# A change to a kernel

A Trainium2 kernel in Tile for eight cores. Each change is traced through the code before it is run; then its result is given, and at the end why.

## The inputs

From the reference program:

~~~python
D_MODEL = 1024
BATCH = 1
SEQ = 256
DEPTH = 2
CTX_LEN = 256
GRID_W = 64
HEAD_DIM = 64
ROPE_THETA = 10000.0
EPS = 1e-6
Q_BLOCK = 128
N_BRANCH = 4
BRANCH_WIDTH = 256
A_HEADS = 4
A_KV_HEADS = 2
B_HEADS = 4
B_Q_RANK = 256
B_KV_RANK = 128
B_NOPE = 64
B_ROPE = 32
B_V = 64
C_HEADS = 4
C_KV_HEADS = 2
WINDOW = 128
WIN_BLOCK = 128
POOL_WINDOWS = (2, 4, 8, 16)
POOL_GROUPS = 4
POOL_DIM = 64
D_FF = ((8 * D_MODEL + 3 * 256 - 1) // (3 * 256)) * 256
IN_SPLITS = (A_HEADS * HEAD_DIM, A_KV_HEADS * HEAD_DIM, A_KV_HEADS * HEAD_DIM,
             B_Q_RANK, B_KV_RANK, B_ROPE,
             C_HEADS * HEAD_DIM, C_KV_HEADS * HEAD_DIM, C_KV_HEADS * HEAD_DIM,
             POOL_GROUPS * POOL_DIM, N_BRANCH * D_MODEL)
D_IN = sum(IN_SPLITS)
kernel_name = 'hybrid_prefix_diffusion_block'
_drawn_inputs = setup_float32
def setup_float32(seed: int = 0) -> dict:
    key = jax.random.key(0)
    ks = iter(jax.random.split(key, 32))
    f32 = jnp.float32
    L = DEPTH
    def nrm(shape, fan_in):
        return jax.random.normal(next(ks), shape, f32) * fan_in ** -0.5
    def gain(shape, noise=0.02):
        return 1.0 + noise * jax.random.normal(next(ks), shape, f32)
    return {
        'x': jax.random.normal(next(ks), (BATCH, SEQ, D_MODEL), f32),
        'c': jax.random.normal(next(ks), (BATCH, D_MODEL), f32),
        'ctx': jax.random.normal(next(ks), (BATCH, CTX_LEN, D_MODEL), f32),
        'c_ctx': jax.random.normal(next(ks), (D_MODEL,), f32),
        'ada_w': nrm((L, D_MODEL, 6 * D_MODEL), D_MODEL),
        'ada_b': 0.02 * jax.random.normal(next(ks), (L, 6 * D_MODEL), f32),
        'mix_pre_g': gain((L, D_MODEL)),
        'mix_post_g': gain((L, D_MODEL)),
        'ffn_pre_g': gain((L, D_MODEL)),
        'ffn_post_g': gain((L, D_MODEL)),
        'w_in': nrm((L, D_MODEL, D_IN), D_MODEL),
        'a_qn_g': gain((L, HEAD_DIM)),
        'a_kn_g': gain((L, HEAD_DIM)),
        'b_qa_g': gain((L, B_Q_RANK)),
        'b_kva_g': gain((L, B_KV_RANK)),
        'b_w_qb': nrm((L, B_Q_RANK, B_HEADS * (B_NOPE + B_ROPE)), B_Q_RANK),
        'b_w_kvb': nrm((L, B_KV_RANK, B_HEADS * (B_NOPE + B_V)), B_KV_RANK),
        'c_sink': jax.random.normal(next(ks), (L, C_HEADS), f32),
        'd_w_pool': nrm((L, POOL_GROUPS, POOL_DIM, POOL_DIM), POOL_DIM),
        'd_scale': gain((L, POOL_GROUPS * POOL_DIM), 0.1),
        'w_branch': nrm((L, N_BRANCH, BRANCH_WIDTH, D_MODEL), BRANCH_WIDTH),
        'w_out': nrm((L, D_MODEL, D_MODEL), D_MODEL),
        'w_ffn1': nrm((L, D_MODEL, D_FF), D_MODEL),
        'w_ffn3': nrm((L, D_MODEL, D_FF), D_MODEL),
        'w_ffn2': nrm((L, D_FF, D_MODEL), D_FF),
    }
def setup_float32(seed=0):
    import zlib
    import numpy as np
    out = dict(_drawn_inputs(seed))
    spreads = {}
    factors = {'mix_pre_g': 3.89,
     'mix_post_g': 3.946,
     'ffn_pre_g': 3.545,
     'ffn_post_g': 4.506,
     'a_qn_g': 8.0,
     'a_kn_g': 8.0,
     'b_qa_g': 8.0,
     'b_kva_g': 8.0,
     'c_sink': 8.0}
    for name, (base, spread) in spreads.items():
        noise = np.random.default_rng([zlib.crc32(name.encode()), seed]).standard_normal(out[name].shape)
        drawn = base * np.exp(spread * noise) if base else spread * noise
        out[name] = jnp.asarray(drawn.astype(out[name].dtype))
    for name, factor in factors.items():
        out[name] = (out[name] * factor).astype(out[name].dtype)
    return out
def setup_inputs():
    return {k: jnp.asarray(v).astype(jnp.bfloat16) for k, v in setup_float32(0).items()}
~~~

## The kernel

This version passes the check below. Parts that the changes do not touch are left out, as marked.

~~~python
import numpy as np
import ml_dtypes
from concourse import mybir
import concourse.bass as bass
F32 = mybir.dt.float32
F16 = mybir.dt.float16
BF = mybir.dt.bfloat16
ALU = mybir.AluOpType
AF = mybir.ActivationFunctionType
AX = mybir.AxisListType
EPS = 1e-6
X, C = 0, 1
def input_shard_spec():
    ax = ("core_a", "core_b", "hbm")
    return {
        "ada_w": (None, ax, None),
        "w_ffn1": (None, None, ax),
        "w_ffn3": (None, None, ax),
        "w_ffn2": (None, ax, None),
    }
def _host_tables():
    pos = np.arange(256)
    row, col = pos // 64, pos % 64
    def rope(rot):
        n = rot // 4
        inv = 10000.0 ** (-np.arange(n) / n)
        ang = np.concatenate([row[:, None] * inv, col[:, None] * inv], -1)
        c, s = np.cos(ang), np.sin(ang)
        return np.concatenate([c, c], -1), np.concatenate([-s, s], -1)
# ... lines 30 to 34 left out
    for pid in range(8):
# ... lines 36 to 42 left out
        B = np.zeros((256, 256))
# ... lines 44 to 52 left out
def kernel(tc, ins, outs):
# ... lines 54 to 72 left out
    s_ = pid // 4
# ... lines 74 to 76 left out
    with es:
# ... lines 78 to 84 left out
        def wt(shape, dt, tag, bufs=1):
            return wp.tile(shape, dt, tag=tag, name=tag, bufs=bufs)
        def kt(shape, dt, tag, bufs=2):
            return kp.tile(shape, dt, tag=tag, name=tag, bufs=bufs)
        def ct(shape, dt, name):
            return cp.tile(shape, dt, name=name)
        def mm_ps(shape, dt=F32):
            return pmm.tile(shape, dt, tag="mm", name="mmps")
        def at_ps(shape, dt=F32):
            return pat.tile(shape, dt, tag="at", name="atps")
        def sm_ps(shape, dt=F32):
            return psm.tile(shape, dt, tag="sm", name="smps")
        bank = psm.tile([128, 512], F32, name="bank")
        wps = bank[:, 0:256]
        ms_i = [0]
        def warm(n):
            with fence(T):
                for _ in range(n):
                    tc.keep_in_program_order(T.matmul(wps, lhsT=idh2[:, 0:128], rhs=idh2[:], start=True, stop=True, skip_group_check=True))
        V, S, T, P = nc.vector, nc.scalar, nc.tensor, nc.gpsimd
# ... lines 105 to 107 left out
        SYNC = mybir.DependencyInfo(mybir.DependencyClass.Sync, mybir.DependencyReason.DATA)
# ... lines 109 to 115 left out
        @contextmanager
        def fence(*engs):
            with ExitStack() as st:
                for e in engs:
                    i = last_on(e)
                    if i is not None:
                        st.enter_context(tc.issue_after(i))
                yield
        NOSYNC = mybir.DependencyInfo(mybir.DependencyClass.NoSync, mybir.DependencyReason.DATA)
        @contextmanager
        def ordered(*engs):
            es_ = {e.engine for e in engs}
            n0 = len(nc.cur_bb.bb.instructions)
            yield
            prev = {}
            for i in list(nc.cur_bb.bb.instructions)[n0:]:
                if i.engine in es_:
                    if i.engine in prev:
                        tc.add_manual_dep(i, prev[i.engine].name, NOSYNC, reason="ordered")
                    prev[i.engine] = i
        def weave(a, b, lead):
            for _ in range(lead):
                next(a, None)
            live = [b, a]
            while live:
                for g in list(live):
                    if next(g, live) is live:
                        live.remove(g)
        def run(g):
            for _ in g:
                pass
        def hold(d, ins):
            tc.add_manual_dep(d.ins, ins.ins.name, SYNC)
            return d
        def rsq(dst, src, eps):
            p, n = dst.shape
            x = kp.tile([p, n], F32, tag=f"rsx{n}", name="rsx", bufs=2)
            t = kp.tile([p, n], F32, tag=f"rst{n}", name="rst", bufs=2)
            V.tensor_scalar(x[:], src, eps, None, ALU.add)
            V.tensor_scalar(dst.bitcast(I32), x[:].bitcast(I32), -0.5, float(0x5F1FFFF9), ALU.mult, ALU.add)
            for a, m in ((1.68191391, -0.703952253), (1.5, -0.5)):
                V.tensor_tensor(t[:], dst, dst, ALU.mult)
                V.scalar_tensor_tensor(t[:], t[:], m, x[:], ALU.mult, ALU.mult)
                V.scalar_tensor_tensor(dst, t[:], a, dst, ALU.add, ALU.mult)
        r_mA = rp.tile([128, 8, 32], F32, name="r_mA")
        r_sh = rp.tile([128, 2, 1344], F16, name="r_sh")
        r_mB = r_sh[:].rearrange("p a b -> p (a b)")[:, 0:2560].bitcast(F32).rearrange("p (a b) -> p a b", a=8)
        big = rp.tile([128, 4, 8, 256], F16, tag="big", name="big")
        r_h0 = [[big[:, 2 * i + p] for p in range(2)] for i in range(2)]
        r_h1 = [rp.tile([128, 8, 256], F16, name=f"r_h1{i}") for i in range(2)]
        zdt = [F32, F16]
        r_z1 = [[rp.tile([128, 2, 672], F32, name=f"r_z10{i}") for i in range(2)],
                [r_sh[:, i].rearrange("p (t c) -> p t c", t=2) for i in range(2)]]
        r_z2 = [[rp.tile([128, 2, 256], zdt[l], name=f"r_z2{l}{i}") for i in range(2)] for l in range(2)]
        sts = [(0, X), (0, C), (1, X)]
        r_o, r_g, r_h2, r_f = {}, {}, {}, {}
        def recv_tiles(l, st):
            k = (l, st)
            r_o[k] = rp.tile([128, 8, 64], F16, tag=f"r_o{st}", name=f"r_o{l}{st}")
            r_g[k] = rp.tile([128, 8, 128], F16, tag=f"r_g{st}", name=f"r_g{l}{st}")
            r_h2[k] = rp.tile([128, 8, 8, 32], F16, tag=f"r_h2{st}", name=f"r_h2{l}{st}")
            r_f[k] = rp.tile([128, 8, 256], F16, tag=f"r_f{st}", name=f"r_f{l}{st}")
            return [r_o[k], r_g[k], r_h2[k], r_f[k]]
        allr = [r_mA, r_sh, big, *r_h1, *r_z1[0], *[a for b in r_z2 for a in b],
                *recv_tiles(0, X), *recv_tiles(0, C)]
# ... lines 181 to 183 left out
        CC = [cc]
        def bcast(pairs, kind, pat):
            cc = CC[0]
            sem = cc.sems[sem_i[0]]
            sem_i[0] += 1
            tot = 0
            for o, i in pairs:
                tot += cc.remote_dma_broadcast_einops(o, i, remote_sem=sem, **{kind: pat})
            cc.wait_inc(sem, tot, acquire=[o for o, _ in pairs])
# ... lines 193 to 223 left out
        chain = []
        def bg(out, in_, after=None):
            d = dma(out=out, in_=in_)
            if after is not None:
                hold(d, after)
            if len(chain) >= 2:
                hold(d, chain[-2])
            chain.append(d)
            return d
        def load_wg(l, w, after=None):
            wi = ins["w_in"][l].rearrange("(k p) c -> p k c", p=128)
            w["wg"] = wt([128, 8, 512], BF, "wg")
            for q in range(2):
                bg(w["wg"][:, 4 * q:4 * q + 4, :], wi[:, 4 * q:4 * q + 4, bass.ds(pid * 512 + 1696, 512)], after)
# ... lines 238 to 258 left out
        def prep(l, w):
            zd = zdt[l]
            scf = ct([128, 4], F32, f"scf{l}")
            S.copy(scf[:, 0:2], sm["sc"][:, 2 * l:2 * l + 2])
            S.copy(scf[:, 2:3], sm["sc"][:, 4 + l:5 + l])
            S.copy(scf[:, 3:4], sm["sc"][:, 6 + l:7 + l])
            w["sink"] = scf[:, 3:4]
            w["sink8"] = ct([128, 1], F32, f"sks{l}")
            S.mul(w["sink8"][:], scf[:, 3:4], 8.0)
            w["wqf"] = ct([128, 2, 96], zd, f"wqf{l}")
            for k in range(2):
                S.activation(w["wqf"][:, k, :], sm["wqb"][:, l, k, :], AF.Copy, scale=scf[:, k:k + 1])
            w["wkf"] = ct([128, 128], zd, f"wkf{l}")
            S.activation(w["wkf"][:], sm["wkv"][:, l, :], AF.Copy, scale=scf[:, 2:3])
            g3 = ct([128, 3, 64], zd, f"g3{l}")
            S.copy(g3[:, 0, :], sm["gr"][:, l, 0:64])
            S.copy(g3[:, 1:3, :], sm["gr"][:, l, 64:128].unsqueeze(1).to_broadcast([128, 2, 64]))
            w["g3"] = g3
            cs = ct([128, 3, 2, 64], zd, f"cs{l}")
            sn = ct([128, 3, 2, 64], zd, f"sn{l}")
            pc64 = perf[:, 0:192].rearrange("p (a d) -> p a d", a=3)
            ps64 = perf[:, 192:384].rearrange("p (a d) -> p a d", a=3)
            V.tensor_tensor(cs[:, :, 0, :], pc64, g3[:], ALU.mult)
            S.copy(cs[:, :, 1, :], pc64)
            for a, b in ((0, 32), (32, 0)):
                V.tensor_tensor(sn[:, :, 0, a:a + 32], ps64[:, :, a:a + 32], g3[:, :, b:b + 32], ALU.mult)
            S.copy(sn[:, :, 1, :], ps64)
            w["cs"], w["sn"] = cs, sn
            if l == 0:
                w["cs32"] = perf[:, 384:480].rearrange("p (a d) -> p a d", a=3)
                w["sn32"] = perf[:, 480:576].rearrange("p (a d) -> p a d", a=3)
            else:
                p32 = ct([128, 2, 3, 32], F16, "p32")
                S.copy(p32[:].rearrange("p a b c -> p (a b c)"), perf[:, 384:576])
                w["cs32"], w["sn32"] = p32[:, 0], p32[:, 1]
            w["wpool"] = ct([64, 64], F16, f"wpool{l}")
            V.scalar_tensor_tensor(w["wpool"][:], sm["pw"][:, l, 0, :], 0.5, sm["pw"][:, l, 1, :], ALU.mult, ALU.mult)
        def load_rest(l, w):
            w["wb"] = wt([128, 2, 512], BF, "wb")
            b_ = pid // 2
            dh_ = pid % 2
            src = ins["w_branch"][l, bass.ds(b_, 1), :, bass.ds(dh_ * 512, 512)].rearrange("a (k p) c -> p (a k) c", p=128)
            bg(w["wb"][:], src)
            w["wo"] = wt([128, 8, 1024], BF, "wo")
            so = ins["w_out"][l].rearrange("(k p) c -> p k c", p=128)
            for q in range(8):
                bg(w["wo"][:, q, :], so[:, q, :])
            w13 = wt([128, 2, 8, 352], BF, "w13")
            w["w1"] = w13[:, 0]
            w["w3"] = w13[:, 1]
            s1 = ins["w_ffn1"][l].rearrange("(k p) c -> p k c", p=128)
            s3 = ins["w_ffn3"][l].rearrange("(k p) c -> p k c", p=128)
            for q in range(4):
                bg(w["w1"][:, 2 * q:2 * q + 2, :], s1[:, 2 * q:2 * q + 2, :])
                bg(w["w3"][:, 2 * q:2 * q + 2, :], s3[:, 2 * q:2 * q + 2, :])
            w["w2"] = wt([128, 3, 1024], BF, "w2")
            for q in range(2):
                bg(w["w2"][:, q, :], ins["w_ffn2"][l, 128 * q:128 * q + 128, :])
            bg(w["w2"][0:96, 2, :], ins["w_ffn2"][l, 256:352, :])
        W = [None, None]
# ... lines 319 to 335 left out
        def ada_mm(aw, lo, n, dst):
            ps = mm_ps([128, n, 2, 2])
            for i in range(n):
                T.matmul(ps[:, i].rearrange("p a b -> p (a b)"), lhsT=aw[:, (lo + i) * 128:(lo + i + 1) * 128],
                         rhs=shl[:].rearrange("p a b -> p (a b)"), start=True, stop=True)
            V.tensor_copy(dst, ps[:, :, 0, :])
            V.tensor_tensor(dst, dst, ps[:, :, 1, :], ALU.add)
        mA = ct([128, 16, 2], F32, "mA")
        ada_mm(ada[0], 0, 16, mA[:])
        bcast([(r_mA[:], mA[:].rearrange("p a b -> p (a b)"))], "repeat", "R p f -> S p R f")
        pcA = ct([128, 96], F32, "pcA")
        pcG = ct([128, 64], F32, "pcG")
        pp = at_ps([128, 160], BF)
        T.transpose(pp[:, 0:96], prA[:], idb[0:96, 0:96])
        T.transpose(pp[:, 96:160], prG[:], idb[0:64, 0:64])
        S.copy(pcA[:], pp[:, 0:96])
        S.copy(pcG[:], pp[:, 96:160])
        xf = kt([64, 1024], F32, "fs", 1)
        ss0 = ct([64, 1], F32, "ss0")
        S.activation(xf[:], xin[:], AF.Square, accum_out=ss0[:])
        rr0 = ct([64, 1], F32, "rr0")
        rsq(rr0[:], ss0[:], 1024 * EPS)
        V.tensor_scalar(rr0[:], rr0[:], 32.0, None, ALU.mult)
        V.tensor_scalar(xf[:], xin[:], rr0[:, 0:1], None, ALU.mult)
        xn = kt([128, 2, 8, 32], F32, "gs", 1)
        xall = ct([128, 8, 2, 32], F32, "xall")
        xps = mm_ps([128, 8, 64])
        for k in range(8):
            T.transpose(xps[:, k, :], xf[:, k * 128:(k + 1) * 128], idf[0:64, 0:64])
        for st in range(2):
            V.tensor_copy(xn[:, st], xps[:, :, st * 32:st * 32 + 32])
        xps = mm_ps([128, 8, 64], BF)
        for k in range(8):
            T.transpose(xps[:, k, :], xin[:, k * 128:(k + 1) * 128], idb[0:64, 0:64])
        S.copy(xall[:].rearrange("p k s t -> p (k s t)"), xps[:].rearrange("p k t -> p (k t)"))
        warm(20)
        def mod_sum(dst, rbuf, l, lo, n, off):
            V.tensor_reduce(dst, rbuf[:, :, off:off + 2 * n].rearrange("p r f -> p f r"), AX.X, ALU.add)
            V.tensor_tensor(mods[l][:, lo:lo + n, :], mods[l][:, lo:lo + n, :],
                            pcA[:, 48 * l + lo:48 * l + lo + n].unsqueeze(2).to_broadcast([128, n, 2]), ALU.add)
        def fl(l, lo, n):
            return mods[l][:, lo:lo + n, :].rearrange("p a b -> p (a b)")
        mod_sum(fl(0, 0, 16), r_mA, 0, 0, 16, 0)
        par = [dict(), dict()]
        def mkpar(l, name, modi, gi, plus1):
            t = ct([128, 8, 2], F32, f"{name}{l}")
            g = pcG[:, 16 * gi + 8 * l:16 * gi + 8 * l + 8].unsqueeze(2).to_broadcast([128, 8, 2])
            m = mods[l][:, modi * 8:modi * 8 + 8, :]
            if plus1:
# ... lines 385 to 390 left out
        BOTH = (X, C)
        def xv(sts):
            return xall[:] if sts == BOTH else xall[:, :, sts, :]
        def bk(t, st):
            if st == BOTH:
                return t.unsqueeze(3).to_broadcast([128, 8, 2, 32])
            return t[:, :, st:st + 1].to_broadcast([128, 8, 32])
        for st in (C, X):
# ... lines 399 to 406 left out
        def mods_rest():
            mB = ct([128, 80, 2], F32, "mB")
            ada_mm(ada[0], 16, 32, mB[:, 0:32])
            ada_mm(ada[1], 0, 24, mB[:, 32:56])
            ada_mm(ada[1], 24, 24, mB[:, 56:80])
            bcast([(r_mB, mB[:].rearrange("p a b -> p (a b)"))], "repeat", "R p f -> S p R f")
        def mods_sum():
            mod_sum(fl(0, 16, 32), r_mB, 0, 16, 32, 0)
            mod_sum(fl(1, 0, 48), r_mB, 1, 0, 48, 64)
            mkpar(0, "ga1", 2, 1, False)
            mkpar(0, "a2", 4, 2, True)
            mkpar(0, "ga2", 5, 3, False)
            mkpar(1, "a1", 1, 0, True)
            mkpar(1, "ga1", 2, 1, False)
            mkpar(1, "a2", 4, 2, True)
            mkpar(1, "ga2", 5, 3, False)
        KV = {}
        def z_phase(l, st):
            w = W[l]["wz"]
            full = (l == 0 or st == X)
            npass = 2 if l == 0 else 1
            def hT(sl, p, k):
                return r_h0[st][p][:, k, sl] if l == 0 else r_h1[st][:, k, sl]
            zs1 = kt([128, 2, 84], zdt[l], f"zs1{l}")
            zs2 = kt([128, 2, 32], zdt[l], f"zs2{l}")
            for t in range(2):
                ps = mm_ps([128, 116])
                for p in range(npass):
                    for k in range(8):
                        T.matmul(ps[:], lhsT=hT(slice(128 * t, 128 * t + 128), p, k), rhs=w[:, k, 0:116],
                                 start=(p == 0 and k == 0), stop=(p == npass - 1 and k == 7))
                e1 = S.copy(zs1[:, t, :], ps[:, 0:84])
                e2 = V.tensor_copy(zs2[:, t, :], ps[:, 84:116])
            bcast([(r_z1[l][st][:, :, :], zs1[:]), (r_z2[l][st][:], zs2[:])], "repeat", "R p t c -> S p t (R c)")
            qk = kt([128, 3, 2, 64], zdt[l], f"qk{l}")
            ss = kt([128, 8], F32, "ss")
            u = None
            if full:
                junk = kt([128, 256], F32, "junk", 1)
                ps = mm_ps([128, 128])
                for p in range(npass):
                    for k in range(8):
                        T.matmul(ps[:], lhsT=hT(bass.ds(s_ * 128, 128), p, k), rhs=w[:, k, 180:308],
                                 start=(p == 0 and k == 0), stop=(p == npass - 1 and k == 7))
                S.copy(qk[:, 0].rearrange("p a d -> p (a d)"), ps[:])
                S.activation(junk[:, 0:64], ps[:, 0:64], AF.Square, scale=0.125, accum_out=ss[:, 0:1])
                u = kt([128, 2, 64], F16, "u")
                ps = mm_ps([128, 2, 64])
                for t in range(2):
                    for k in range(8):
                        T.matmul(ps[:, t, :], lhsT=hT(slice(128 * t, 128 * t + 128), 0, k), rhs=w[:, k, 116:180],
                                 start=(k == 0), stop=(k == 7))
                S.copy(u[:].rearrange("p a c -> p (a c)"), ps[:].rearrange("p a c -> p (a c)"))
            else:
                V.memset(ss[:, 0:4], 1.0)
            return dict(u=u, qk=qk, full=full, ss=ss, act=e1, dve=e2)
        def rope(out, t, cs, sn, tmp):
            h = t.shape[-1] // 2
            V.tensor_tensor(tmp[..., 0:h], t[..., h:2 * h], sn[..., 0:h], ALU.mult)
            V.tensor_tensor(tmp[..., h:2 * h], t[..., 0:h], sn[..., h:2 * h], ALU.mult)
            V.tensor_tensor(t, t, cs, ALU.mult)
            V.tensor_tensor(out, t, tmp, ALU.add)
        def post(l, st, z, f=()):
            f = dict(f)
            nop = lambda: None
            w = W[l]
            zd = zdt[l]
            ident = idf[:] if l == 0 else idh
            z1, z2 = r_z1[l][st], r_z2[l][st]
            full, qk, ss = z["full"], z["qk"], z["ss"]
            a0 = 0 if full else 1
            kA = z1[:, :, bass.ds(kv_ * 64, 64)]
            ps = at_ps([128, 4, 128], zd)
            if full:
                qb_raw = kt([128, 2, 128], zd, f"qbr{l}", 1)
                S.copy(qb_raw[:].rearrange("p a c -> p (a c)"), z1[:, bass.ds(s_, 1), 256:512].rearrange("p a c -> p (a c)"))
                for k in range(2):
                    T.transpose(ps[:, k, :], qb_raw[:, k, :], ident)
            for t in range(2):
                T.transpose(ps[:, 2 + t, :], z1[:, t, 512:640], ident)
            f.get(1, nop)()
            sq = kt([128, 2, 64], F32, "sq")
            V.scalar_tensor_tensor(sq[:], kA, 1.0 / 64, kA, ALU.mult, ALU.mult)
            V.tensor_reduce(ss[:, 1:3], sq[:], AX.X, ALU.add)
            junk = kt([128, 256], F32, "junk", 1)
            if full:
                S.activation(junk[:], z1[:, bass.ds(s_, 1), 256:512].rearrange("p a c -> p (a c)"), AF.Square, scale=1.0 / 16, accum_out=ss[:, 3:4])
            for t in range(2):
                S.activation(junk[:, 0:128], z1[:, t, 512:640], AF.Square, scale=float(128 ** -0.5), accum_out=ss[:, 4 + t:5 + t])
            i0 = 0 if full else 2
            latT = kt([128, 4, 128], zd, f"latT{l}", 1)
            S.copy(latT[:, i0:4].rearrange("p a b -> p (a b)"), ps[:, i0:4].rearrange("p a b -> p (a b)"))
            S.copy(qk[:, 1:3, 1, :], z2[:, :, bass.ds(kv_ * 64, 64)])
            rl = kt([128, 8], F32, "rl")
            rsq(rl[:, a0:6], ss[:, a0:6], EPS)
            V.tensor_tensor(qk[:, 1:3, 0, :], kA, rl[:, 1:3].unsqueeze(2).to_broadcast([128, 2, 64]), ALU.mult)
            if full:
                V.tensor_scalar(qk[:, 0, 0, :], qk[:, 0, 0, :], rl[:, 0:1], None, ALU.mult)
            if st == X:
                rt = kt([128, 3, 2, 64], zd, f"rt{l}", 1)
                rope(qk[:, a0:3], qk[:, a0:3], w["cs"][:, a0:3], w["sn"][:, a0:3], rt[:, a0:3])
            else:
                V.tensor_tensor(qk[:, a0:3, 0, :], qk[:, a0:3, 0, :], w["g3"][:, a0:3], ALU.mult)
            ps2 = at_ps([128, 512])
            if full:
                for k in range(2):
                    T.matmul(ps2[:, 0:96], lhsT=latT[:, k, :], rhs=w["wqf"][:, k, :], start=(k == 0), stop=(k == 1))
            for t in range(2):
                T.matmul(ps2[:, 128 + t * 128:256 + t * 128], lhsT=latT[:, 2 + t, :], rhs=w["wkf"][:], start=True, stop=True)
            f.get(2, nop)()
            ps = at_ps([128, 3, 128], zd)
            for i in range(a0, 3):
                T.transpose(ps[:, i, :], qk[:, i].rearrange("p a d -> p (a d)"), ident)
            qkT = kt([128, 3, 128], zd, f"qkT{l}", 2)
            S.copy(qkT[:, a0:3].rearrange("p a b -> p (a b)"), ps[:, a0:3].rearrange("p a b -> p (a b)"))
            f.get(3, nop)()
            qkb = kt([128, 3, 96], zd, f"qkb{l}")
            S.copy(qkb[:, 1:3, 64:96], z1[:, :, 640:672])
            psk = ps2[:, 128:384].rearrange("p (t c) -> p t c", t=2)
            rk = rl[:, 4:6].unsqueeze(2).to_broadcast([128, 2, 64])
            if full:
                V.tensor_scalar(qkb[:, 0, :], ps2[:, 0:96], rl[:, 3:4], None, ALU.mult)
            V.tensor_tensor(qkb[:, 1:3, 0:64], psk[:, :, 0:64], rk, ALU.mult)
            if st == X:
                rt = kt([128, 3, 32], zd, f"rt32{l}", 1)
                rope(qkb[:, a0:3, 64:96], qkb[:, a0:3, 64:96], w["cs32"][:, a0:3], w["sn32"][:, a0:3], rt[:, a0:3])
            vb = kt([128, 2, 64], F16, "vb", 3)
            V.tensor_tensor(vb[:], psk[:, :, 64:128], rk, ALU.mult)
            ps = at_ps([96, 3, 128], zd)
            for i in range(a0, 3):
                T.transpose(ps[:, i, :], qkb[:, i, :], ident)
            qkbT = kt([96, 3, 128], zd, f"qkbT{l}", 2)
            V.tensor_copy(qkbT[:, a0:3], ps[:, a0:3])
            f.get(4, nop)()
            if l == 0:
                vac = kt([128, 2, 2, 64], F16, "vac", 2)
                S.copy(vac[:, :, 0, :], z1[:, :, bass.ds(kv_ * 64 + 128, 64)])
                S.copy(vac[:, :, 1, :], z2[:, :, bass.ds(kv_ * 64 + 128, 64)])
                v = [[vac[:, t, i, :] for t in range(2)] for i in range(2)]
            else:
                v = [[r[:, t, bass.ds(kv_ * 64 + 128, 64)] for t in range(2)] for r in (z1, z2)]
            KV[(l, st)] = dict(qkT=qkT, qkbT=qkbT, v=[v[0], [vb[:, t, :] for t in range(2)], v[1]], u=z["u"])
        def attn(l, st, f=()):
            f = dict(f)
            nop = lambda: None
            w = W[l]
            me = KV[(l, st)]
            srcs = [KV[(l, C)]] + ([me] if st == X else [])
            nk = 2 * len(srcs)
            os_ = kt([128, 8, 64], F16, "os")
            S_, st_, pb_, pT_ = [], [], [], []
            for b in (0, 2, 1):
                ps = at_ps([128, nk * 128])
                S_.append((b, ps))
                for i, kvs in enumerate(srcs):
                    o = ps[:, i * 256:(i + 1) * 256]
                    if b == 1:
                        lh, rh = me["qkbT"][:, 0, :], kvs["qkbT"][:, 1:3, :]
                    else:
                        r0 = 0 if b == 0 else 64
                        lh, rh = me["qkT"][r0:r0 + 64, 0, :], kvs["qkT"][r0:r0 + 64, 1:3, :]
                    msk = (b == 2 and i == 1)
                    T.matmul(o, lhsT=lh, rhs=rh.rearrange("p a b -> p (a b)"), start=True, stop=not msk, skip_group_check=True)
                    if msk:
                        T.matmul(o, lhsT=idb, rhs=mask[:], start=False, stop=True, skip_group_check=True)
            dp = mm_ps([64, 128])
            for t in range(2):
                T.matmul(dp[:], lhsT=me["u"][:, t, :], rhs=band[:, t, :], start=(t == 0), stop=(t == 1))
            f.get(1, nop)()
            for b, ps in S_:
                sc = 96 ** -0.5 if b == 1 else 0.125
                stt = kt([128, 4], F32, "ast", 6)
                st_.append(stt)
                V.reduce_max(stt[:, 0:1], ps[:], axis=AX.X)
                if b == 2:
                    V.tensor_scalar(stt[:, 0:1], stt[:, 0:1], w["sink8"][:, 0:1], -sc, ALU.max, ALU.mult)
                else:
                    V.tensor_scalar(stt[:, 0:1], stt[:, 0:1], -sc, None, ALU.mult)
                pb = kt([128, 512], F16, "pb", 3)
                pb_.append(pb)
                S.activation(pb[:, 0:nk * 128], ps[:], AF.Exp, bias=stt[:, 0:1], scale=sc, accum_out=stt[:, 1:2])
                if b == 2:
                    S.activation(stt[:, 2:3], w["sink"], AF.Exp, bias=stt[:, 0:1])
            dT = kt([64, 128], F16, "dT")
            V.tensor_copy(dT[:], dp[:])
            po = at_ps([128, 4, 64])
            for n, (b, ps) in enumerate(S_):
                pt = mm_ps([128, nk, 128], F16)
                for i in range(nk):
                    T.transpose(pt[:, i, :], pb_[n][:, i * 128:(i + 1) * 128], idh)
                pT = kt([128, 4, 128], F16, "pT", 3)
                V.tensor_copy(pT[:, 0:nk], pt[:])
                pT_.append(pT)
                stt = st_[n]
                if b == 2:
                    V.tensor_tensor(stt[:, 1:2], stt[:, 1:2], stt[:, 2:3], ALU.add)
                V.reciprocal(stt[:, 3:4], stt[:, 1:2])
                f.get(2 + n, nop)()
            T.matmul(po[:, 3, :], lhsT=dT[:], rhs=w["wpool"][:], start=True, stop=True)
            V.tensor_copy(os_[:, 6:8, :], po[:, 3, :].unsqueeze(1).to_broadcast([128, 2, 64]))
            for n, (b, ps) in enumerate(S_):
                for i in range(nk):
                    T.matmul(po[:, b, :], lhsT=pT_[n][:, i, :], rhs=srcs[i // 2]["v"][b][i % 2], start=(i == 0), stop=(i == nk - 1))
                V.tensor_scalar(os_[:, 2 * b:2 * b + 2, :], po[:, b, :].unsqueeze(1).to_broadcast([128, 2, 64]), st_[n][:, 3:4], 0.5, ALU.mult, ALU.mult)
            bcast([(r_o[(l, st)][:], os_[:])], "rearrange", "R p S f -> S p R f")
        pf_act, pf_dve = [], []
        def gates(l, st, j, gt=None):
            wg = W[l]["wg"]
            if gt is None:
                gt = kt([128, 4, 256], F16, "gt")
            with fence(T):
                ps = mm_ps([128, 256])
                for k in range(8):
                    rh = r_h0[st][0][:, k, :] if l == 0 else r_h1[st][:, k, :]
                    T.matmul(ps[:], lhsT=wg[:, k, j * 128:(j + 1) * 128], rhs=rh, start=(k == 0), stop=(k == 7))
            S.activation(gt[:, j, :], ps[:], AF.Tanh, scale=0.5)
            return gt
        def merge(l, st, gt):
            wb = W[l]["wb"]
            ob = r_o[(l, st)]
            ps = at_ps([128, 2, 256], F16)
            for s in range(2):
                for ft in range(2):
                    T.transpose(ps[:, ft, s * 128:(s + 1) * 128],
                                ob[:, 4 * s + 2 * ft:4 * s + 2 * ft + 2, :].rearrange("p a b -> p (a b)"), idh)
            oT = kt([128, 2, 256], F16, "oT", 1)
            V.tensor_copy(oT[:], ps[:])
            gs = kt([128, 8, 4, 32], F16, "gs", 1)
            for jj in range(2):
                ps = mm_ps([128, 2, 256])
                for j2 in range(2):
                    j = jj * 2 + j2
                    for ft in range(2):
                        T.matmul(ps[:, j2, :], lhsT=wb[:, ft, j * 128:(j + 1) * 128], rhs=oT[:, ft, :], start=(ft == 0), stop=(ft == 1))
                for j2 in range(2):
                    j = jj * 2 + j2
                    V.scalar_tensor_tensor(gs[:, :, j, :], gt[:, j, :].rearrange("p (s t) -> p s t", s=8), 1.0,
                                           ps[:, j2, :].rearrange("p (s t) -> p s t", s=8), ALU.add, ALU.mult)
            bcast([(r_g[(l, st)][:], gs[:].rearrange("p s j t -> p s (j t)"))], "rearrange", "R p S f -> S p R f")
        def mean_r(src, out):
            n = 32
# ... lines 648 to 682 left out
        def nextn(l, st, a, shi, tokmajor=False):
# ... lines 684 to 698 left out
        def wout(l, st):
            wo = W[l]["wo"]
            g = kt([128, 8, 32], F16, "g", 2)
            gb = r_g[(l, st)]
            t1 = kt([128, 4, 128], F16, "t1g", 1)
            V.tensor_tensor(t1[:], gb[:, 0:4, :], gb[:, 4:8, :], ALU.add)
            yield
            gv = g[:].rearrange("p (d j) t -> p d (j t)", d=2)
            V.tensor_tensor(gv, t1[:, 0:2, :], t1[:, 2:4, :], ALU.add)
            yield
            ps = mm_ps([128, 8, 32])
            for m in range(8):
                for k in range(8):
                    T.matmul(ps[:, m, :], lhsT=wo[:, k, m * 128:(m + 1) * 128], rhs=g[:, k, :], start=(k == 0), stop=(k == 7))
            yield from upd(l, st, ps[:], "ga1")
            yield from nextn(l, st, "a2", 3)
# ... lines 715 to 730 left out
        def ffn_down(l, st, u):
# ... lines 732 to 741 left out
            for mm in range(4):
# ... lines 743 to 746 left out
                if mm % 2 == 0:
                    S.copy(o, i_)
                else:
                    V.tensor_copy(o, i_)
            bcast([(r_f[(l, st)][:], fs[:].rearrange("p s m t -> p s (m t)"))], "rearrange", "R p S f -> S p R f")
        def tail_sum(l, st):
            fb = r_f[(l, st)]
            ps = mm_ps([128, 8, 32])
            for r in range(8):
                T.matmul(ps[:].rearrange("p a b -> p (a b)"), lhsT=halfh, rhs=fb[:, r, :], start=(r == 0), stop=(r == 7))
            return ps
        def ffn_tail(l, st, ps):
            run(upd(l, st, ps[:], "ga2"))
            run(nextn(1, st, "a1", 0, True))
        zc = z_phase(0, C)
        zx = z_phase(0, X)
        load_wg(0, W[0], zx["act"])
        hold(dma(out=band[:], in_=d_band[bass.ds(pid, 1), :, :, :].rearrange("a p t c -> (a p) t c")), zx["act"])
        dma(out=mask[:], in_=d_mask[bass.ds(pid, 1), :, :].rearrange("a p c -> (a p) c"))
        for q in range(2):
            bg(ada[0][:, 2048 + 2048 * q:4096 + 2048 * q], ins["ada_w"][0, :, 2048 + 2048 * q:4096 + 2048 * q])
        ada[1] = wt([128, 6144], BF, "w13")
        for q in range(3):
            bg(ada[1][:, 2048 * q:2048 * q + 2048], ins["ada_w"][1, :, 2048 * q:2048 * q + 2048])
        with tc.issue_after(zc["act"].ins), tc.issue_after(zc["dve"].ins):
            prep(0, W[0])
        gt = {}
        def G(l, st, j):
            def go():
                gt[(l, st)] = gates(l, st, j, gt.get((l, st)))
            return go
        warm(12)
        post(0, C, zc, {1: lambda: warm(6), 2: lambda: warm(6), 4: G(0, C, 0)})
        post(0, X, zx, {1: G(0, C, 1), 2: G(0, C, 2), 4: G(0, C, 3)})
        load_rest(0, W[0])
        attn(0, C, {1: G(0, X, 0), 2: G(0, X, 1)})
        with fence(T, V, P):
            mods_rest()
        attn(0, X, {1: G(0, X, 2), 2: G(0, X, 3)})
        gc, gx = gt[(0, C)], gt[(0, X)]
        with fence(T, V):
            merge(0, C, gc)
        mods_sum()
        with fence(T, V):
            merge(0, X, gx)
        with ordered(T, V, S):
            weave(wout(0, C), wout(0, X), 6)
        W[1] = load_w(1)
# ... lines 795 to 798 left out
        load_rest(1, W[1])
        with fence(T):
            pc_ = tail_sum(0, C)
        with fence(T):
            ffn_down(0, X, ux)
        ffn_tail(0, C, pc_)
        with tc.issue_after(pf_act[0].ins), tc.issue_after(pf_dve[0].ins):
            prep(1, W[1])
        with fence(T):
            ffn_tail(0, X, tail_sum(0, X))
        with fence(T):
            zc = z_phase(1, C)
        zx = z_phase(1, X)
        G(1, X, 0)()
        post(1, C, zc, {4: G(1, X, 1)})
        post(1, X, zx, {2: G(1, X, 2)})
        ces.close()
        r_fb = rp.tile([32, 2, 8, 512], BF, tag="big", name="r_fin")
        r_fin = [r_fb[:, i] for i in range(2)]
        CC[0] = es.enter_context(tc.collective(replica_groups=G8, shared_outs=[a[:] for a in recv_tiles(1, X) + [r_fb]], sems=6))
        sem_i[0] = 0
        attn(1, X, {1: G(1, X, 3)})
        gx = gt[(1, X)]
        merge(1, X, gx)
        run(wout(1, X))
        ux = ffn_up(1, X)
        ffn_down(1, X, ux)
        fb = r_f[(1, X)]
        ps = mm_ps([128, 8, 32])
        for r in range(8):
            T.matmul(ps[:].rearrange("p a b -> p (a b)"), lhsT=halfh, rhs=fb[:, r, :], start=(r == 0), stop=(r == 7))
        o = []
        m = mean_r(ps[:], o)
        run(m)
        r = o[0]
        t = kt([128, 8, 32], F32, "upd")
# ... lines 835 to 837 left out
        for i in range(2):
            sl = slice(4 * i, 4 * i + 4)
            V.tensor_tensor(t[:, sl], t[:, sl], r[:, sl], ALU.mult)
            V.tensor_tensor(xb[:, sl], xall[:, sl, X, :], t[:, sl], ALU.add)
            ps = at_ps([32, 4, 128], BF)
            for k in range(4):
                T.transpose(ps[:, k, :], xb[:, 4 * i + k, :], idb)
# ... lines 845 to 848 left out
~~~

## The check

Each version is built for the chip and then run in the instruction-level simulator with its race detector on. The run must end, and the outputs must be finite and agree with the reference within bounds. A version can fail by a data race, a semaphore race, a deadlock, NaN or inf, wrong values, a read of memory that it has not written, or a refusal by the build. The simulator fills memory that was never written with NaN and refuses most reads of bytes that still belong to an earlier tile. Tile gives a tile its slot at its first write; tiles of one tag take their slots in the order in which the code first writes them, while other ready work may be reordered; a deadlock over slots is found when the kernel is built. The race detector takes semaphore waits and drains, with what follows from them, as order. Queue order serves between TensorE's matmuls and transposes, except in the row-tile case below; on another engine it does not order a compute instruction's write after an earlier compute instruction's read, whatever the distance. It also counts as data races, when nothing orders them, two engines on one PSUM bank and 32-partition quadrant, reads included; two matmuls from different row tiles of one tiling mode into one bank and quadrant; and two Pool instructions in which different Q7 cores both read or both write the same 16 partitions, the cores being counted from each operand's start partition. A wait on an engine's compute instruction covers its earlier compute instructions. Most reads of SBUF or PSUM bytes last written under another tensor's name are refused, padding included.

## Change 1, to the kernel above

~~~diff
--- before.py
+++ after.py
@@ -141,6 +141,18 @@
                 for g in list(live):
                     if next(g, live) is live:
                         live.remove(g)
+        def weave_all(*gl):
+            gl = list(gl)
+            r = 0
+            end = object()
+            while gl:
+                for it in list(gl):
+                    if r >= it[1] and next(it[0], end) is end:
+                        gl.remove(it)
+                r += 1
+        def seq(*gs):
+            for g in gs:
+                yield from g
         def run(g):
             for _ in g:
                 pass
@@ -152,11 +164,16 @@
             x = kp.tile([p, n], F32, tag=f"rsx{n}", name="rsx", bufs=2)
             t = kp.tile([p, n], F32, tag=f"rst{n}", name="rst", bufs=2)
             V.tensor_scalar(x[:], src, eps, None, ALU.add)
+            yield
             V.tensor_scalar(dst.bitcast(I32), x[:].bitcast(I32), -0.5, float(0x5F1FFFF9), ALU.mult, ALU.add)
+            yield
             for a, m in ((1.68191391, -0.703952253), (1.5, -0.5)):
                 V.tensor_tensor(t[:], dst, dst, ALU.mult)
+                yield
                 V.scalar_tensor_tensor(t[:], t[:], m, x[:], ALU.mult, ALU.mult)
+                yield
                 V.scalar_tensor_tensor(dst, t[:], a, dst, ALU.add, ALU.mult)
+                yield
         r_mA = rp.tile([128, 8, 32], F32, name="r_mA")
         r_sh = rp.tile([128, 2, 1344], F16, name="r_sh")
         r_mB = r_sh[:].rearrange("p a b -> p (a b)")[:, 0:2560].bitcast(F32).rearrange("p (a b) -> p a b", a=8)
@@ -354,7 +371,7 @@
         ss0 = ct([64, 1], F32, "ss0")
         S.activation(xf[:], xin[:], AF.Square, accum_out=ss0[:])
         rr0 = ct([64, 1], F32, "rr0")
-        rsq(rr0[:], ss0[:], 1024 * EPS)
+        run(rsq(rr0[:], ss0[:], 1024 * EPS))
         V.tensor_scalar(rr0[:], rr0[:], 32.0, None, ALU.mult)
         V.tensor_scalar(xf[:], xin[:], rr0[:, 0:1], None, ALU.mult)
         xn = kt([128, 2, 8, 32], F32, "gs", 1)
@@ -460,84 +477,94 @@
             else:
                 V.memset(ss[:, 0:4], 1.0)
             return dict(u=u, qk=qk, full=full, ss=ss, act=e1, dve=e2)
-        def rope(out, t, cs, sn, tmp):
+        def rope(t, cs, sn, tmp):
             h = t.shape[-1] // 2
             V.tensor_tensor(tmp[..., 0:h], t[..., h:2 * h], sn[..., 0:h], ALU.mult)
             V.tensor_tensor(tmp[..., h:2 * h], t[..., 0:h], sn[..., h:2 * h], ALU.mult)
+            yield
             V.tensor_tensor(t, t, cs, ALU.mult)
-            V.tensor_tensor(out, t, tmp, ALU.add)
-        def post(l, st, z, f=()):
-            f = dict(f)
-            nop = lambda: None
+            yield
+            V.tensor_tensor(t, t, tmp, ALU.add)
+            yield
+        def post(l, st, z):
             w = W[l]
             zd = zdt[l]
             ident = idf[:] if l == 0 else idh
             z1, z2 = r_z1[l][st], r_z2[l][st]
             full, qk, ss = z["full"], z["qk"], z["ss"]
             a0 = 0 if full else 1
+            i0 = 0 if full else 2
             kA = z1[:, :, bass.ds(kv_ * 64, 64)]
-            ps = at_ps([128, 4, 128], zd)
             if full:
                 qb_raw = kt([128, 2, 128], zd, f"qbr{l}", 1)
                 S.copy(qb_raw[:].rearrange("p a c -> p (a c)"), z1[:, bass.ds(s_, 1), 256:512].rearrange("p a c -> p (a c)"))
+            sq = kt([128, 2, 64], F32, "sq")
+            V.scalar_tensor_tensor(sq[:], kA, 1.0 / 64, kA, ALU.mult, ALU.mult)
+            ps = at_ps([128, 4, 128], zd)
+            for t in range(2):
+                T.transpose(ps[:, 2 + t, :], z1[:, t, 512:640], ident)
+            yield
+            V.tensor_reduce(ss[:, 1:3], sq[:], AX.X, ALU.add)
+            junk = kt([128, 256], F32, "junk", 1)
+            for t in range(2):
+                S.activation(junk[:, 0:128], z1[:, t, 512:640], AF.Square, scale=float(128 ** -0.5), accum_out=ss[:, 4 + t:5 + t])
+            if full:
+                S.activation(junk[:], qb_raw[:].rearrange("p a c -> p (a c)"), AF.Square, scale=1.0 / 16, accum_out=ss[:, 3:4])
                 for k in range(2):
                     T.transpose(ps[:, k, :], qb_raw[:, k, :], ident)
-            for t in range(2):
-                T.transpose(ps[:, 2 + t, :], z1[:, t, 512:640], ident)
-            f.get(1, nop)()
-            sq = kt([128, 2, 64], F32, "sq")
-            V.scalar_tensor_tensor(sq[:], kA, 1.0 / 64, kA, ALU.mult, ALU.mult)
-            V.tensor_reduce(ss[:, 1:3], sq[:], AX.X, ALU.add)
-            junk = kt([128, 256], F32, "junk", 1)
-            if full:
-                S.activation(junk[:], z1[:, bass.ds(s_, 1), 256:512].rearrange("p a c -> p (a c)"), AF.Square, scale=1.0 / 16, accum_out=ss[:, 3:4])
-            for t in range(2):
-                S.activation(junk[:, 0:128], z1[:, t, 512:640], AF.Square, scale=float(128 ** -0.5), accum_out=ss[:, 4 + t:5 + t])
-            i0 = 0 if full else 2
+            yield
             latT = kt([128, 4, 128], zd, f"latT{l}", 1)
             S.copy(latT[:, i0:4].rearrange("p a b -> p (a b)"), ps[:, i0:4].rearrange("p a b -> p (a b)"))
+            qkb = kt([128, 3, 96], zd, f"qkb{l}")
+            rl = kt([128, 8], F32, "rl")
+            rs = rsq(rl[:, a0:6], ss[:, a0:6], EPS)
+            next(rs)
+            yield
             S.copy(qk[:, 1:3, 1, :], z2[:, :, bass.ds(kv_ * 64, 64)])
-            rl = kt([128, 8], F32, "rl")
-            rsq(rl[:, a0:6], ss[:, a0:6], EPS)
-            V.tensor_tensor(qk[:, 1:3, 0, :], kA, rl[:, 1:3].unsqueeze(2).to_broadcast([128, 2, 64]), ALU.mult)
-            if full:
-                V.tensor_scalar(qk[:, 0, 0, :], qk[:, 0, 0, :], rl[:, 0:1], None, ALU.mult)
-            if st == X:
-                rt = kt([128, 3, 2, 64], zd, f"rt{l}", 1)
-                rope(qk[:, a0:3], qk[:, a0:3], w["cs"][:, a0:3], w["sn"][:, a0:3], rt[:, a0:3])
-            else:
-                V.tensor_tensor(qk[:, a0:3, 0, :], qk[:, a0:3, 0, :], w["g3"][:, a0:3], ALU.mult)
+            S.copy(qkb[:, 1:3, 64:96], z1[:, :, 640:672])
+            next(rs)
+            yield
             ps2 = at_ps([128, 512])
+            for t in range(2):
+                T.matmul(ps2[:, 128 + t * 128:256 + t * 128], lhsT=latT[:, 2 + t, :], rhs=w["wkf"][:], start=True, stop=True)
             if full:
                 for k in range(2):
                     T.matmul(ps2[:, 0:96], lhsT=latT[:, k, :], rhs=w["wqf"][:, k, :], start=(k == 0), stop=(k == 1))
-            for t in range(2):
-                T.matmul(ps2[:, 128 + t * 128:256 + t * 128], lhsT=latT[:, 2 + t, :], rhs=w["wkf"][:], start=True, stop=True)
-            f.get(2, nop)()
+            yield from rs
+            V.tensor_tensor(qk[:, 1:3, 0, :], kA, rl[:, 1:3].unsqueeze(2).to_broadcast([128, 2, 64]), ALU.mult)
+            yield
+            if full:
+                V.tensor_scalar(qk[:, 0, 0, :], qk[:, 0, 0, :], rl[:, 0:1], None, ALU.mult)
+                yield
+            psk = ps2[:, 128:384].rearrange("p (t c) -> p t c", t=2)
+            rk = rl[:, 4:6].unsqueeze(2).to_broadcast([128, 2, 64])
+            if st == X:
+                rt = kt([128, 3, 2, 64], zd, f"rt{l}", 1)
+                yield from rope(qk[:, a0:3], w["cs"][:, a0:3], w["sn"][:, a0:3], rt[:, a0:3])
+            else:
+                V.tensor_tensor(qk[:, a0:3, 0, :], qk[:, a0:3, 0, :], w["g3"][:, a0:3], ALU.mult)
+                yield
             ps = at_ps([128, 3, 128], zd)
             for i in range(a0, 3):
                 T.transpose(ps[:, i, :], qk[:, i].rearrange("p a d -> p (a d)"), ident)
+            if full:
+                V.tensor_scalar(qkb[:, 0, :], ps2[:, 0:96], rl[:, 3:4], None, ALU.mult)
+                yield
+            V.tensor_tensor(qkb[:, 1:3, 0:64], psk[:, :, 0:64], rk, ALU.mult)
             qkT = kt([128, 3, 128], zd, f"qkT{l}", 2)
             S.copy(qkT[:, a0:3].rearrange("p a b -> p (a b)"), ps[:, a0:3].rearrange("p a b -> p (a b)"))
-            f.get(3, nop)()
-            qkb = kt([128, 3, 96], zd, f"qkb{l}")
-            S.copy(qkb[:, 1:3, 64:96], z1[:, :, 640:672])
-            psk = ps2[:, 128:384].rearrange("p (t c) -> p t c", t=2)
-            rk = rl[:, 4:6].unsqueeze(2).to_broadcast([128, 2, 64])
-            if full:
-                V.tensor_scalar(qkb[:, 0, :], ps2[:, 0:96], rl[:, 3:4], None, ALU.mult)
-            V.tensor_tensor(qkb[:, 1:3, 0:64], psk[:, :, 0:64], rk, ALU.mult)
+            yield
             if st == X:
                 rt = kt([128, 3, 32], zd, f"rt32{l}", 1)
-                rope(qkb[:, a0:3, 64:96], qkb[:, a0:3, 64:96], w["cs32"][:, a0:3], w["sn32"][:, a0:3], rt[:, a0:3])
-            vb = kt([128, 2, 64], F16, "vb", 3)
-            V.tensor_tensor(vb[:], psk[:, :, 64:128], rk, ALU.mult)
+                yield from rope(qkb[:, a0:3, 64:96], w["cs32"][:, a0:3], w["sn32"][:, a0:3], rt[:, a0:3])
             ps = at_ps([96, 3, 128], zd)
             for i in range(a0, 3):
                 T.transpose(ps[:, i, :], qkb[:, i, :], ident)
+            vb = kt([128, 2, 64], F16, "vb", 3)
+            V.tensor_tensor(vb[:], psk[:, :, 64:128], rk, ALU.mult)
+            yield
             qkbT = kt([96, 3, 128], zd, f"qkbT{l}", 2)
             V.tensor_copy(qkbT[:, a0:3], ps[:, a0:3])
-            f.get(4, nop)()
             if l == 0:
                 vac = kt([128, 2, 2, 64], F16, "vac", 2)
                 S.copy(vac[:, :, 0, :], z1[:, :, bass.ds(kv_ * 64 + 128, 64)])
@@ -546,17 +573,20 @@
             else:
                 v = [[r[:, t, bass.ds(kv_ * 64 + 128, 64)] for t in range(2)] for r in (z1, z2)]
             KV[(l, st)] = dict(qkT=qkT, qkbT=qkbT, v=[v[0], [vb[:, t, :] for t in range(2)], v[1]], u=z["u"])
-        def attn(l, st, f=()):
-            f = dict(f)
-            nop = lambda: None
+            yield
+        def attn(l, st):
             w = W[l]
             me = KV[(l, st)]
             srcs = [KV[(l, C)]] + ([me] if st == X else [])
             nk = 2 * len(srcs)
             os_ = kt([128, 8, 64], F16, "os")
             S_, st_, pb_, pT_ = [], [], [], []
-            for b in (0, 2, 1):
-                ps = at_ps([128, nk * 128])
+            pair = mm_ps([128, 2, 256]) if st == C else None
+            for n, b in enumerate((0, 2, 1)):
+                if st == C:
+                    ps = pair[:, n, :] if n < 2 else mm_ps([128, 256])[:]
+                else:
+                    ps = at_ps([128, nk * 128])[:]
                 S_.append((b, ps))
                 for i, kvs in enumerate(srcs):
                     o = ps[:, i * 256:(i + 1) * 256]
@@ -569,24 +599,25 @@
                     T.matmul(o, lhsT=lh, rhs=rh.rearrange("p a b -> p (a b)"), start=True, stop=not msk, skip_group_check=True)
                     if msk:
                         T.matmul(o, lhsT=idb, rhs=mask[:], start=False, stop=True, skip_group_check=True)
+                yield
             dp = mm_ps([64, 128])
             for t in range(2):
                 T.matmul(dp[:], lhsT=me["u"][:, t, :], rhs=band[:, t, :], start=(t == 0), stop=(t == 1))
-            f.get(1, nop)()
             for b, ps in S_:
                 sc = 96 ** -0.5 if b == 1 else 0.125
                 stt = kt([128, 4], F32, "ast", 6)
                 st_.append(stt)
-                V.reduce_max(stt[:, 0:1], ps[:], axis=AX.X)
+                V.reduce_max(stt[:, 0:1], ps, axis=AX.X)
                 if b == 2:
                     V.tensor_scalar(stt[:, 0:1], stt[:, 0:1], w["sink8"][:, 0:1], -sc, ALU.max, ALU.mult)
                 else:
                     V.tensor_scalar(stt[:, 0:1], stt[:, 0:1], -sc, None, ALU.mult)
-                pb = kt([128, 512], F16, "pb", 3)
+                pb = kt([128, 512], F16, "pb", 4)
                 pb_.append(pb)
-                S.activation(pb[:, 0:nk * 128], ps[:], AF.Exp, bias=stt[:, 0:1], scale=sc, accum_out=stt[:, 1:2])
+                S.activation(pb[:, 0:nk * 128], ps, AF.Exp, bias=stt[:, 0:1], scale=sc, accum_out=stt[:, 1:2])
                 if b == 2:
                     S.activation(stt[:, 2:3], w["sink"], AF.Exp, bias=stt[:, 0:1])
+                yield
             dT = kt([64, 128], F16, "dT")
             V.tensor_copy(dT[:], dp[:])
             po = at_ps([128, 4, 64])
@@ -594,33 +625,38 @@
                 pt = mm_ps([128, nk, 128], F16)
                 for i in range(nk):
                     T.transpose(pt[:, i, :], pb_[n][:, i * 128:(i + 1) * 128], idh)
-                pT = kt([128, 4, 128], F16, "pT", 3)
+                if n == 0:
+                    T.matmul(po[:, 3, :], lhsT=dT[:], rhs=w["wpool"][:], start=True, stop=True)
+                pT = kt([128, 4, 128], F16, "pT", 4)
                 V.tensor_copy(pT[:, 0:nk], pt[:])
                 pT_.append(pT)
                 stt = st_[n]
                 if b == 2:
                     V.tensor_tensor(stt[:, 1:2], stt[:, 1:2], stt[:, 2:3], ALU.add)
                 V.reciprocal(stt[:, 3:4], stt[:, 1:2])
-                f.get(2 + n, nop)()
-            T.matmul(po[:, 3, :], lhsT=dT[:], rhs=w["wpool"][:], start=True, stop=True)
-            V.tensor_copy(os_[:, 6:8, :], po[:, 3, :].unsqueeze(1).to_broadcast([128, 2, 64]))
+                yield
+            S.copy(os_[:, 6:8, :], po[:, 3, :].unsqueeze(1).to_broadcast([128, 2, 64]))
             for n, (b, ps) in enumerate(S_):
                 for i in range(nk):
                     T.matmul(po[:, b, :], lhsT=pT_[n][:, i, :], rhs=srcs[i // 2]["v"][b][i % 2], start=(i == 0), stop=(i == nk - 1))
                 V.tensor_scalar(os_[:, 2 * b:2 * b + 2, :], po[:, b, :].unsqueeze(1).to_broadcast([128, 2, 64]), st_[n][:, 3:4], 0.5, ALU.mult, ALU.mult)
+                yield
             bcast([(r_o[(l, st)][:], os_[:])], "rearrange", "R p S f -> S p R f")
+            yield
         pf_act, pf_dve = [], []
-        def gates(l, st, j, gt=None):
+        gt = {}
+        def gates(l, st):
             wg = W[l]["wg"]
-            if gt is None:
-                gt = kt([128, 4, 256], F16, "gt")
-            with fence(T):
+            g = gt[(l, st)] = kt([128, 4, 256], F16, "gt")
+            for j in range(4):
                 ps = mm_ps([128, 256])
                 for k in range(8):
                     rh = r_h0[st][0][:, k, :] if l == 0 else r_h1[st][:, k, :]
                     T.matmul(ps[:], lhsT=wg[:, k, j * 128:(j + 1) * 128], rhs=rh, start=(k == 0), stop=(k == 7))
-            S.activation(gt[:, j, :], ps[:], AF.Tanh, scale=0.5)
-            return gt
+                    if k % 2 == 1 and k < 7:
+                        yield
+                S.activation(g[:, j, :], ps[:], AF.Tanh, scale=0.5)
+                yield
         def merge(l, st, gt):
             wb = W[l]["wb"]
             ob = r_o[(l, st)]
@@ -770,23 +806,20 @@
             bg(ada[1][:, 2048 * q:2048 * q + 2048], ins["ada_w"][1, :, 2048 * q:2048 * q + 2048])
         with tc.issue_after(zc["act"].ins), tc.issue_after(zc["dve"].ins):
             prep(0, W[0])
-        gt = {}
-        def G(l, st, j):
-            def go():
-                gt[(l, st)] = gates(l, st, j, gt.get((l, st)))
-            return go
         warm(12)
-        post(0, C, zc, {1: lambda: warm(6), 2: lambda: warm(6), 4: G(0, C, 0)})
-        post(0, X, zx, {1: G(0, C, 1), 2: G(0, C, 2), 4: G(0, C, 3)})
         load_rest(0, W[0])
-        attn(0, C, {1: G(0, X, 0), 2: G(0, X, 1)})
+        def late_attn(l, st):
+            yield from attn(l, st)
+        with ordered(T, V, S, P):
+            weave_all((seq(post(0, C, zc), late_attn(0, C)), 0), (seq(post(0, X, zx), late_attn(0, X)), 9),
+                      (seq(gates(0, C), gates(0, X)), 18))
         with fence(T, V, P):
             mods_rest()
-        attn(0, X, {1: G(0, X, 2), 2: G(0, X, 3)})
         gc, gx = gt[(0, C)], gt[(0, X)]
+        with fence(V):
+            mods_sum()
         with fence(T, V):
             merge(0, C, gc)
-        mods_sum()
         with fence(T, V):
             merge(0, X, gx)
         with ordered(T, V, S):
@@ -809,15 +842,15 @@
         with fence(T):
             zc = z_phase(1, C)
         zx = z_phase(1, X)
-        G(1, X, 0)()
-        post(1, C, zc, {4: G(1, X, 1)})
-        post(1, X, zx, {2: G(1, X, 2)})
+        with ordered(T, V, S, P):
+            weave_all((post(1, C, zc), 0), (post(1, X, zx), 9), (gates(1, X), 6))
         ces.close()
         r_fb = rp.tile([32, 2, 8, 512], BF, tag="big", name="r_fin")
         r_fin = [r_fb[:, i] for i in range(2)]
         CC[0] = es.enter_context(tc.collective(replica_groups=G8, shared_outs=[a[:] for a in recv_tiles(1, X) + [r_fb]], sems=6))
         sem_i[0] = 0
-        attn(1, X, {1: G(1, X, 3)})
+        with ordered(T, V, S, P):
+            run(attn(1, X))
         gx = gt[(1, X)]
         merge(1, X, gx)
         run(wout(1, X))
~~~

### Trace

1. The diff, in order.
 - `weave_all` and `seq` are new drivers for generators.
 - `rsq` becomes a generator of 8 yields; the `rr0` call is wrapped in `run`.
 - `rope` becomes a generator writing in place, with 3 yields.
 - `post` loses its callbacks and yields. It touches tags `at`, `qbr`, `latT`, `junk`, `rl`, `qkb`, `rt`, `vb`.
 - `attn` yields. For `st == C` the scores move from `at` tiles to `mm`: one `pair` [128,2,256] for branches 0 and 2, and one [128,256] for branch 1. `pb` and `pT` go from 3 to 4 buffers. The `wpool` matmul moves up, and one copy moves from V to S.
 - `gates` becomes a generator over four `j`.
 - The level-0 main sequence is woven inside `ordered(T, V, S, P)`; `mods_rest` follows both attentions, and `mods_sum` moves before the merges.
 - Level 1 is woven likewise; `attn(1, X)` runs inside `ordered`.

2. Rounds of the level-0 weave. C starts at 0, X at 9, gates at 18, visited in that order within a round. `post(0, C)`: r0 transposes; r1 squares; r2 `latT` and the first `rsq` op; r3 the second; r4 `ps2` matmuls with the third `rsq` op, through r9; r10 and r11 scale `qk`; r12 `g3`; r13 transposes of `qk`; r14 `qkT`; r15 transposes of `qkb`; r16 `qkbT` and `KV`. `attn(0, C)`: r17 branch 0, r18 branch 2, r19 branch 1, r20 to r22 softmax with `dp` at r20, r23 to r25 transposes, r26 to r28 values, r29 broadcast. X is 9 later, plus 2 from r23 on for its rope, so `attn(0, X)` begins at r31. `KV[(0, C)]` exists from r16, so its lookup at r31 succeeds.

3. Does `rsq` still run whole? `next(rs)` twice, then `yield from rs` takes the other six ops before `rl` is read at r10. `mean_r`, `upd` and `nextn` are left out or partly so, and whether one of them calls `rsq` cannot be seen; no verdict is taken from that.

4. One-buffer tags under fixed engine order: can an X tile wait for a C reader that is queued behind it? `qbr0`: C is read at r1 and X is written at r9. `latT0`: C is read by T at r4 and X is written at r11. `junk` is used only on S in order. `rt0` and `rt320` are used by X only. Every old reader precedes the new writer. `ast` has 6 for exactly 6 tiles; `pb` 4 has C's readers at r23 to r25 before X's writes from r34. No cycle here.

5. `at` slots. The old `attn(0, X)` wrote three score tiles before reading any, so there are at least 3. First writes: C `ps` r0, C `ps2` r4, X `ps` r9, C `qk` r13, X `ps2` r13, C `qkb` r15, C `po` r23, X `qk` r24, X `qkb` r29, X scores r31 to r33, X `po` r37. At r13 C's first tile (read r2) and X's first (read r11) are free. At r15 C's `qk` tile is free by the r14 S copy. At r29 `ps2` of X and `po` of C may still be held, and X's `qk` tile (read r25) frees one. At r33 the previous tiles are done. Three suffice.

6. `mm` slots. First writes: `pair` r17, gate 0 r18, branch 1 r19, `dp` r20, gate 1 r22, `pt` r23, r24, r25. With 3 slots `dp` waits for `pair`, whose last readers are the r21 `reduce_max` and Exp. On S the Exp at r21 is ahead of gate 0's Tanh, and on V nothing ahead of it needs T beyond r20. So it frees. `pt` at r23 takes branch 1's slot (Exp r22) or `dp`'s (`dT` r23). With only 2 slots, `dp` would need gate 0 finished, while gate 0's matmuls k4 to k7 stand behind `dp` on T: a cycle. The pool sizes stand in lines left out. `bank` and at least three `at` tiles leave room for 3 in eight banks, so a deadlock is not shown.

7. `pair` itself. It is [128, 2, 256] F32, 2048 bytes, exactly one PSUM bank. `ps = pair[:, n, :] if n < 2` puts branch 0 (n = 0) in columns 0 to 255 and branch 2 (n = 1) in columns 256 to 511 of that bank. The operands are
 `r0 = 0 if b == 0 else 64` and `me["qkT"][r0:r0 + 64, 0, :], kvs["qkT"][r0:r0 + 64, 1:3, :]`.
 Branch 0 contracts over partitions 0-63 and branch 2 over 64-127. Both have K = 64 and M = 128: the same tiling mode (64 rows, all columns), at row tiles 0 and 64. Both write all four quadrants of the one bank. Is anything but queue order between them?

8. T order around them: r17, C branch 0; r17, X is at its own round 8, an `rsq` op on V only; gates have not started. r18, C branch 2 comes first. The two matmuls are adjacent on T. `ordered` adds `NOSYNC` edges, which only fix the issue order. For a second write into one bank of one tile by TensorE, Tile leaves queue order alone. Could a semaphore wait of branch 2 cover branch 0 by consequence? Branch 2 reads `qkT`, written by S at r14, before branch 0; the slot was taken by branch 0. V and S touch nothing produced by the branch 0 matmul before the r20 `reduce_max`. No wait on T's progress lies between them.

9. The Trainium skill's PSUM page says different row tiles cannot access the same PSUM bank at the same time, and that two such TensorE writes into one bank and quadrant raise the collision or give wrong sums; the disjoint column halves do not help. The check counts exactly this as a data race, queue order not serving across row tiles.

10. Does the old code hold the same pattern? There each branch had its own `at_ps` tile, so branches 0 and 2 lay in different banks. Its mask matmul, `lhsT=idb` with K = 128, follows a K = 64 matmul in one bank, but in another tiling mode. In `po`, the `wpool` matmul has K = 64 at row 0 and the others K = 128: again different modes. So the pairing is the new element. `attn(1, X)` and `attn(0, X)` keep separate tiles.

11. Remaining places. `S.copy(os_[:, 6:8, :], po[...])` reads PSUM on ScalarE, which is legal; it shares a bank with T and V, and Tile serializes different engines on one bank. `junk` squaring now reads `qb_raw`, written by S at r0, the same values. `mods_sum` follows the `bcast` into `r_mB` in program order. The extra `pb` and `pT` buffers cost 1 KiB each per partition; the total cannot be formed. In level 1 C's `post` is not full, and `a0 = 1`, `i0 = 2` slices match as before.

12. Weighing: the build is expected to get past its slots if `mm` has 3, as the bank budget permits. Then every core that runs `attn(0, C)` meets two adjacent matmuls from row tiles 0 and 64 in one bank, on every schedule since `ordered` pins T. That is a certain data race; a build deadlock over `mm` is only possible. The forecast is a data race on `pair`.

Verdict before the run: it fails with a data race (chance of passing: 5 in 100).

### Result

The version failed with a data race.

~~~text
concourse.bass_interp.WorkerRaceCondition: Worker process crashed during simulation: 1 (exit code 1), 2 (exit code 1), 3 (exit code 1), 4 (exit code 1), 5 (exit code 1), 6 (exit code 1), 7 (exit code 1)
Worker 1 raised bass_rust.PsumBankConflict: PSUM bank conflict (core 0): PE WRITE(mmps_650) and the earlier PE WRITE(mmps_650) both use PSUM bank 3, partitions 0-31, and nothing orders them: the earlier instruction is PE instruction #403 and engine PE is only synchronized with PE instructions through #395. PSUM collision: two Tensor Engine matmuls from different row tiles (stationary operands at SBUF partitions 0 and 64, tiling mode 64x128) write the same PSUM bank quadrant (partitions 0-127 and 0-127) without ordering. The PE array runs different row tiles of one tiling mode concurrently; on  [cut]
Prior Instruction I-651 :  PE Matmult wait:S[Activation_88]>=41 out=[dt.float32@mmps_650_set:[[512, 128], [1, 256]]] in=[dt.float32@qkT0_633_set+128:[[384, 64], [1, 256]], dt.float32@qkT0_633_set:[[384, 64], [1, 128]]] start_tensor_calc=True stop_tensor_calc=True tile_size=(64, 128) tile_position=(0, 0)  layer=timed_kernel
Current Instruction I-653 :  PE Matmult out=[dt.float32@mmps_650_set+256:[[512, 128], [1, 256]]] in=[dt.float32@qkT0_633_set+24704:[[384, 64], [1, 256]], dt.float32@qkT0_633_set+24576:[[384, 64], [1, 128]]] start_tensor_calc=True stop_tensor_calc=True tile_size=(64, 128) tile_position=(64, 0)  update:S[PE_88]+=2 layer=timed_kernel
Prior Instruction Traceback:
File "kernel.py", line 814, in kernel
weave_all((seq(post(0, C, zc), late_attn(0, C)), 0), (seq(post(0, X, zx), late_attn(0, X)), 9),
File "kernel.py", line 150, in weave_all
if r >= it[1] and next(it[0], end) is end:
File "kernel.py", line 155, in seq
yield from g
~~~

## Trying a fix

Steps 7 to 9 found it. I-651 is branch 0 and I-653 branch 2, writing offsets 0 and +256 of mmps_650 in bank 3 from row tiles 0 and 64, mode 64x128; PE is synchronized only through #395, not #403. The two branches need different banks.

~~~diff
--- before.py
+++ after.py
@@ -585,5 +585,5 @@
             for n, b in enumerate((0, 2, 1)):
                 if st == C:
-                    ps = pair[:, n, :] if n < 2 else mm_ps([128, 256])[:]
+                    ps = pair[:, n - 1, :] if n > 0 else mm_ps([128, 256])[:]
                 else:
                     ps = at_ps([128, nk * 128])[:]
~~~

Branch 0 gets its own bank; branch 2 shares with branch 1, whose K = 96 should take the 128-row mode, as the K = 128 mask matmul after branch 2 already does safely. The mm count stays the same. `dp` can take branch 0's slot after its r20 Exp, ahead of gate 0's Tanh, so no cycle appears. The main risk is a later fault hidden by the first, in the reordered `mods_sum` or level 1. Chance of passing: 80 in 100.

The patched version passed the check.

The run confirms that the build still gets its slots and that no row-tile conflict or hidden second fault remains in the check; the patched version was not run on a chip. The patch cures the fault and adds no wait between branches 0 and 2. It keeps the shared `pair` tile and the number of `mm` tiles, and gives up only which branches share. Which slot `dp` takes is not shown.

## Why change 1 failed

The Trainium skill's PSUM page gives the deciding rule: TensorE writes from different row tiles of one tiling mode may not meet unordered in one bank and quadrant. Before the change, one `at_ps` tile per branch kept branches 0 and 2 in separate banks.

A chip is harmed too: the page reports error 1004 or silently wrong sums.

The trace in hindsight. The verdict was right, through the right cause. Steps 7 to 9 decided it.

Step 2 is false in "9 later, plus 2 from r23 on for its rope": the first rope adds 2, and the second, on `qkb`, adds 3 more, so X's attention lags by 14 (r17 to r31). Its r31 is right. In step 5, "so there are at least 3" does not follow from the old code, where a third score tile could have waited for the readers of the first; that the program was built shows that the `at` slots sufficed.

The result settles the doubt in step 6: the program was built, so the `mm` slots sufficed, and the patched version, which keeps the number of `mm` tiles, was built without such a deadlock too. Steps 3 and 6 left unseen lines open, as they said.

To carry over. When a change packs matmul outputs that had separate PSUM tiles into one bank, compare the start partitions and row counts of their stationary operands: different row tiles of one tiling mode that write a common 32-partition quadrant need separate banks, or a real wait or an explicit drain between them, even when adjacent on TensorE's queue and writing disjoint columns.
